# A change to a kernel

A Trainium2 kernel in Tile. Each change is traced through the code before it is run; then its result is given, and at the end why.

## The inputs

From the reference program:

~~~python
D_MODEL = 1024
BATCH = 1
SEQ = 256
DEPTH = 2
GRID_W = 64
CTX_LEN = 256
HEAD_DIM = 64
ROPE_BASE = 10000.0
RMS_EPS = 1e-6
GLA_HEADS = 4
GLA_DK = 32
GLA_DV = 64
GLA_LR = 16
GLA_NORMALIZER = 16.0
GLA_CHUNK = 64
DIFF_HEADS = 4
DIFF_HD = 64
DIFF_QB = 128
NA_HEADS = 4
NA_HD = 64
WIN_R = 8
WIN_C = 16
GLA_QK = GLA_HEADS * GLA_DK
GLA_V = GLA_HEADS * GLA_DV
DIFF_QK = DIFF_HEADS * 2 * DIFF_HD
DIFF_V = DIFF_HEADS * 2 * DIFF_HD
NA_W = NA_HEADS * NA_HD
MIX_WIDTH = GLA_V + DIFF_V + NA_W
IN_NAMES = ('gq', 'gk', 'gv', 'gg', 'gdf', 'gdb', 'dq', 'dk', 'dv', 'nq', 'nk', 'nv')
IN_SIZES = (GLA_QK, GLA_QK, GLA_V, GLA_V, GLA_LR, GLA_LR, DIFF_QK, DIFF_QK, DIFF_V, NA_W, NA_W, NA_W)
IN_COLS = sum(IN_SIZES)
FFN_DENSE = 2816
N_EXPERTS = 8
TOP_K = 2
FFN_EXPERT = 3584
N_DENSE = (DEPTH + 1) // 2
N_MOE = DEPTH // 2
kernel_name = 'hymba_gla_diff_natten_moe_prefix_dit'
_drawn_inputs = setup_inputs
def setup_inputs(seed: int = 0) -> dict:
    key = jax.random.key(seed)
    ks = jax.random.split(key, 24)
    f32 = jnp.float32
    nrm = lambda k, shape, s: jax.random.normal(k, shape, f32) * s
    D = D_MODEL
    return {
        'x': nrm(ks[0], (BATCH, SEQ, D), 1.0),
        'c': nrm(ks[1], (BATCH, D), 1.0),
        'ctx': nrm(ks[2], (BATCH, CTX_LEN, D), 1.0),
        'c_ctx': nrm(ks[3], (D,), 1.0),
        'w_mod': nrm(ks[4], (DEPTH, D, 6 * D), 0.5 * D ** -0.5),
        'b_mod': nrm(ks[5], (DEPTH, 6 * D), 0.01),
        'g_norm1': 1.0 + nrm(ks[6], (DEPTH, D), 0.1),
        'g_norm2': 1.0 + nrm(ks[7], (DEPTH, D), 0.1),
        'w_in': nrm(ks[8], (DEPTH, D, IN_COLS), D ** -0.5),
        'gla_w_dec_up': nrm(ks[9], (DEPTH, 2, GLA_LR, GLA_QK), GLA_LR ** -0.5),
        'gla_b_dec': nrm(ks[10], (DEPTH, 2, GLA_QK), 0.1),
        'gla_g_norm': 1.0 + nrm(ks[11], (DEPTH, GLA_DV), 0.1),
        'diff_lambda': nrm(ks[12], (DEPTH, 4, DIFF_HD), 0.1),
        'diff_g_norm': 1.0 + nrm(ks[13], (DEPTH, 2 * DIFF_HD), 0.1),
        'na_rpb': nrm(ks[14], (DEPTH, NA_HEADS, 2 * WIN_R - 1, 2 * WIN_C - 1), 0.1),
        'w_out': nrm(ks[15], (DEPTH, MIX_WIDTH, D), MIX_WIDTH ** -0.5),
        'w_ffn_gate': nrm(ks[16], (N_DENSE, D, FFN_DENSE), D ** -0.5),
        'w_ffn_up': nrm(ks[17], (N_DENSE, D, FFN_DENSE), D ** -0.5),
        'w_ffn_down': nrm(ks[18], (N_DENSE, FFN_DENSE, D), FFN_DENSE ** -0.5),
        'w_router': nrm(ks[19], (N_MOE, D, N_EXPERTS), D ** -0.5),
        'w_moe_gate': nrm(ks[20], (N_MOE, N_EXPERTS, D, FFN_EXPERT), D ** -0.5),
        'w_moe_up': nrm(ks[21], (N_MOE, N_EXPERTS, D, FFN_EXPERT), D ** -0.5),
        'w_moe_down': nrm(ks[22], (N_MOE, N_EXPERTS, FFN_EXPERT, D), FFN_EXPERT ** -0.5),
        'g_final': 1.0 + nrm(ks[23], (D,), 0.1),
    }
def setup_inputs(seed=0):
    import zlib
    import numpy as np
    out = dict(_drawn_inputs(seed))
    spreads = {}
    factors = {'b_mod': 3.014,
     'gla_b_dec': 6.884,
     'gla_g_norm': 3.104,
     'diff_lambda': 4.234,
     'na_rpb': 33.234}
    for name, (base, spread) in spreads.items():
        noise = np.random.default_rng([zlib.crc32(name.encode()), seed]).standard_normal(out[name].shape)
        drawn = base * np.exp(spread * noise) if base else spread * noise
        out[name] = __import__('jax').numpy.asarray(drawn.astype(out[name].dtype))
    for name, factor in factors.items():
        out[name] = (out[name] * factor).astype(out[name].dtype)
    return out
~~~

## The kernel

This version passes the check below. Parts that the changes do not touch are left out, as marked.

~~~python
import math
from contextlib import ExitStack
import numpy as np
import concourse.bass as bass
import concourse.tile as tile
from concourse import mybir
from concourse.bass import ds, ts
from concourse.masks import make_identity
from concourse._compat import with_exitstack
F32 = mybir.dt.float32
F32R = mybir.dt.float32r
U32 = mybir.dt.uint32
I32 = mybir.dt.int32
AF = mybir.ActivationFunctionType
ALU = mybir.AluOpType
AX = mybir.AxisListType
PSUM = bass.MemoryType.PSUM
P = 128
D = 1024
KD = 8
NL = 256
NT = 512
FD = 2816
FE = 3584
NE = 8
EPS = 1e-6
PRI = 1
FILLS = "21011010111002110010110011100|11|11100021101|00|2101101110212121110|2".split("|")
PF = (1, 3)
NBIG = 4
FB = 896
FK = FB // 128
CAPS = [P] * NBIG + [P // 2] * (NE - NBIG)
LN_EXP = "natural_log_exp_and_others"
C_GQ, C_GV, C_GD, C_DQ, C_DK, C_DV, C_NQ, C_NK, C_NV = 0, 256, 768, 800, 1312, 1824, 2336, 2592, 2848
TAB = {}
TAB_N = 0
# ... lines 38 to 41 left out
TAB_C = TAB["triu"][0]
TAB_D = TAB["scF"][0] - TAB_C
def host_consts():
    t = np.zeros((P, TAB_N), np.float32)
    def put(name, v):
        o, n = TAB[name]
        t[:, o:o + n] = np.asarray(v, np.float32).reshape(-1, n)
# ... lines 49 to 75 left out
    same = (p[:, None] // 64) == (p[None, :] // 64)
# ... lines 77 to 84 left out
):
    nc = tc.nc
    act = nc.scalar.activation
    tt = nc.vector.tensor_tensor
# ... lines 89 to 91 left out
    def f32(ap):
        return ap.bitcast(F32)
    const = ctx.enter_context(tc.tile_pool(name="const", bufs=1))
    ident = const.tile([P, P], F32, name="ident")
    make_identity(nc, ident)
    ones = const.tile([P, P], F32, name="ones")
    nc.vector.memset(ones, 1.0)
    eps_t = const.tile([P, 1], F32, name="eps_t")
    nc.vector.memset(eps_t, EPS)
    res = ctx.enter_context(tc.tile_pool(name="res", bufs=1))
    xT = res.tile([P, KD, NT], F32, name="xT")
    vT = const.tile([P, 2, P], F32, name="vT")
    modT = [const.tile([P, 48, 2], F32, name=f"modT{l}") for l in range(2)]
    Sz = const.tile([P, KD, 32], F32, name="Sz")
    nc.gpsimd.memset(Sz, 0.0)
    big = ExitStack()
    wk = big.enter_context(tc.tile_pool(name="wk", bufs=2))
    hp = big.enter_context(tc.tile_pool(name="hp", bufs=1))
    wp = big.enter_context(tc.tile_pool(name="wp", bufs=2))
    pmm = big.enter_context(tc.tile_pool(name="pmm", bufs=2, space=PSUM))
    ptp = big.enter_context(tc.tile_pool(name="ptp", bufs=2, space=PSUM))
    psc = big.enter_context(tc.tile_pool(name="psc", bufs=4, space=PSUM))
    def tmp(name):
        return wk.tile([P, 512], F32, tag="t", name=name, bufs=8)
    def bank(pool, name):
        return pool.tile([P, 512], F32, tag="b", name=name)
    def load_w(dram, kk, n):
        w32 = wp.tile([P, 2048], F32, tag="w32", name="w32", bufs=3)
        wh = wp.tile([P, 2048], F32R, tag="wh", name="wh", bufs=2)
        wl = wp.tile([P, 2048], F32R, tag="wl", name="wl", bufs=2)
        m = kk * n
        with tc.high_priority(offset=PRI):
            nc.sync.dma_start(w32[:, :m].rearrange("p (k n) -> p k n", n=n), dram)
            act(wh[:, :m], w32[:, :m], AF.Copy)
            tt(wl[:, :m], w32[:, :m], f32(wh[:, :m]), ALU.subtract)
        return (wh[:, :m].rearrange("p (k n) -> p k n", n=n),
                wl[:, :m].rearrange("p (k n) -> p k n", n=n))
    def mm3(ps, stat, mov, first, last):
        (sh, sl), (mh, ml) = stat, mov
        mm(ps, lhsT=sh, rhs=mh, start=first, stop=False)
        mm(ps, lhsT=sh, rhs=ml, start=False, stop=False)
        mm(ps, lhsT=sl, rhs=mh, start=False, stop=last)
# ... lines 134 to 149 left out
    sp = sps.enter_context(tc.tile_pool(name="sp", bufs=14))
    xld = []
    for t in range(4):
        xld.append(sp.tile([P, D], F32, tag="ld", name="xld"))
        nc.sync.dma_start(xld[t], (x if t < 2 else ctxt)[0, (t % 2) * P:(t % 2) * P + P, :])
    ssq0 = const.tile([P, 4], F32, name="ssq0")
    for t in range(4):
        jk = wp.tile([P, 1024], F32, tag="wmod", name="sqj", bufs=3)
# ... lines 158 to 176 left out
    sc_e = const.tile([P, 16], F32, name="sc_e")
# ... lines 178 to 182 left out
    def mod_finish(l, c0, ps, n):
        row = tmp("mrow")
        act(row[:, :n], ps[:, :n], AF.Copy)
        pt = bank(ptp, "ptmod")
        nq = n // P
        for q in range(nq):
            nc.tensor.transpose(pt[:, q * P:(q + 1) * P], row[:, q * P:(q + 1) * P], ident)
        mt = modT[l][:, c0 // P:c0 // P + nq, :]
        nc.vector.reduce_sum(mt, pt[:, :n].rearrange("p (q g s) -> p q s g", g=4, s=32)[:, :, 0:2, :], axis=AX.X)
        tt(mt, mt, bmT[l][:, c0 // P:c0 // P + nq].unsqueeze(2).to_broadcast([P, nq, 2]), ALU.add)
    def mod_cols(l, c0, n, pool=None):
        ps = bank(psc, "psmod")
        for k0 in (0, 4):
            if pool:
                w32 = pool.tile([P, D], F32, tag="ld", name="wmod0")
            else:
                w32 = wp.tile([P, 1024], F32, tag="wmod", name="wmod", bufs=3)
# ... lines 200 to 206 left out
    Amod = const.tile([P, 2, 2, KD, 2], F32, name="Amod")
    def make_A(l, n, ks=(0, 2, 4, 6)):
        g = (g1T if n == 0 else g2T)[l]
        o = 8 if n == 0 else 32
        for k in ks:
            a = Amod[:, l, n, k:k + 2]
            nc.vector.tensor_scalar_add(a, modT[l][:, o + k:o + k + 2, :], 1.0)
            tt(a, a, g[:, k:k + 2].unsqueeze(2).to_broadcast([P, 2, 2]), ALU.mult)
    def sumsq(acc, k, W):
        sq = tmp("sq")
        dst = acc[0] if k == 0 else sq
        act(dst[:, :W], xT[:, k, :W], AF.Square)
        if k == KD - 1:
            acc.append(sq)
        elif k:
            tt(acc[0][:, :W], acc[0][:, :W], sq[:, :W], ALU.add)
    def norm_rstd(acc, W):
        ps = bank(psc, "psn")
        for i in range(2):
            mm(ps[:, :W], lhsT=ones, rhs=acc[i][:, :W], start=i == 0, stop=i == 1)
        r = tmp("rstd")
        act(r[:, :W], ps[:, :W], AF.Ln, bias=eps_t, scale=1.0 / D)
        act(r[:, :W], r[:, :W], AF.Exp, scale=-0.5)
        return r
    def h_tiles():
        return (hp.tile([P, KD, NT], F32R, tag="hH", name="hH"),
                hp.tile([P, KD, NT], F32R, tag="hL", name="hL"))
    def norm_mod(l, n, r, W, h, ks=range(KD)):
        hH, hL = h
        o = 0 if n == 0 else 24
        for k in ks:
            t = tmp("nt")
            for s in range(W // NL):
                cs = slice(s * NL, s * NL + NL)
                sh = modT[l][:, o + k, s:s + 1]
                stt(t[:, cs], xT[:, k, cs], Amod[:, l, n, k, s:s + 1], r[:, cs], op0=ALU.mult, op1=ALU.mult)
                act(hH[:, k, cs], t[:, cs], AF.Identity, bias=sh)
                stt(hL[:, k, cs], t[:, cs], sh, f32(hH[:, k, cs]), op0=ALU.add, op1=ALU.subtract)
    def tb(name, src=None, base=0):
        o, n = TAB[name]
        return (src if src is not None else tab)[:, o - base:o - base + n]
    flip = [0]
    def copy_bal(dst, src, scale=None):
        flip[0] ^= 1
        if flip[0]:
            act(dst, src, AF.Copy, scale=1.0 if scale is None else scale)
        elif scale is None:
            nc.vector.tensor_copy(dst, src)
        else:
            nc.vector.tensor_scalar_mul(dst, src, scale)
    def win(l, c0, n):
        return w_in[l, :, c0:c0 + n].rearrange("(k p) n -> p k n", p=P)
    class FirstProj:
        def __init__(self, l, W):
            self.l, self.W = l, W
        def load(self):
            g32 = tmp("g32")[:, :256]
            g = wk.tile([P, 512], F32R, tag="t", name="gdw", bufs=8)
            nc.sync.dma_start(g32.rearrange("p (k n) -> p k n", n=32), win(self.l, C_GD, 32))
            gv = g.rearrange("p (k s n) -> p k s n", s=2, n=32)
            g3 = g32.rearrange("p (k n) -> p k n", n=32)
            act(gv[:, :, 0], g3, AF.Copy)
            tt(gv[:, :, 1], g3, f32(gv[:, :, 0]), ALU.subtract)
            self.ws = [g.rearrange("p (k n) -> p k n", n=64), load_w(win(self.l, C_GQ, 256), KD, 256)]
            self.ps = [bank(psc, "psp"), bank(pmm, "psp"), bank(pmm, "psp")]
        def load_v(self):
            self.wv = load_w(win(self.l, C_GV, 256), KD, 256)
        def run(self, h, ks):
            for k in ks:
                for j in range(2):
                    mm(self.ps[0][:64, :], lhsT=self.ws[0][:, k, :], rhs=h[j][:, k, :], start=k == 0 and j == 0, stop=k == KD - 1 and j == 1)
                for i, wc in ((1, self.W), (2, NT)):
                    m0, w = (i - 1) * P, self.ws[1]
                    mm3(self.ps[i][:, :wc], (w[0][:, k, m0:m0 + P], w[1][:, k, m0:m0 + P]),
                        (h[0][:, k, :wc], h[1][:, k, :wc]), k == 0, k == KD - 1)
        def out(self, dsts):
            for i, (d, n) in enumerate(zip(dsts, (64, P, P))):
                copy_bal(d[:n], self.ps[i][:n, :d.shape[1]])
# ... lines 285 to 303 left out
    def proj_tok(l, h, c0, ncols, tiles, dst, w0=None):
        hH, hL = h
        for b0 in range(0, ncols, 256):
            w = w0 or load_w(win(l, c0 + b0, 256), KD, 256)
            for t in tiles:
                ps = bank(pmm, "psq")
                for k in range(KD):
                    mm3(ps[:, :256], (hH[:, k, t * P:(t + 1) * P], hL[:, k, t * P:(t + 1) * P]),
                        (w[0][:, k, :], w[1][:, k, :]), k == 0, k == KD - 1)
                copy_bal(dst[:, t, b0:b0 + 256], ps[:, :256])
    def gla(l, h, fp, gqk, gv, gg, qdt, kit, stl, fill):
        full = l == 0
        QW = NT if full else NL
# ... lines 317 to 343 left out
        for d in range(2):
# ... lines 345 to 361 left out
            dec = wk.tile([P, 8], F32, tag="gdec", name="gdec")
# ... lines 363 to 384 left out
            S = None
            st = {}
            us = {}
            for tp in ((2, 0) if d == 0 else (2, 0)):
# ... lines 389 to 399 left out
                for n in order:
# ... lines 401 to 411 left out
                    S = Sn
# ... lines 413 to 416 left out
        for t in qt:
            parts = []
            for d in range(2):
# ... lines 420 to 424 left out
                am = (wk.tile([P, 512], F32, tag="att", name="gat", bufs=4) if d == 0 else tmp("gatb")).rearrange("p (h n) -> p h n", n=P)
# ... lines 426 to 432 left out
        for t in qt:
# ... lines 434 to 448 left out
            ss = wk.tile([P, 4], F32, tag="gss", name="gss")
# ... lines 450 to 458 left out
    def gla_mix(l, gg, mixH, mixL):
        for t in range(4 if l == 0 else 2):
            pt = bank(ptp, "pto")
            for j in range(2):
                nc.tensor.transpose(pt[:, j * P:(j + 1) * P], gg[:, t, j * P:(j + 1) * P], ident)
            pv = pt[:, :256].rearrange("p (j n) -> p j n", n=P)
            cs = slice(t * P, (t + 1) * P)
            act(mixH[:, 0:2, cs], pv, AF.Copy, scale=ggT[l])
            stt(mixL[:, 0:2, cs], pv, ggT[l], f32(mixH[:, 0:2, cs]), op0=ALU.mult, op1=ALU.subtract)
    def softmax_rows(ps, W, nsum, pe, col):
        mx = wk.tile([P, 1], F32, tag="mx", name="mx", bufs=6)
        nc.vector.tensor_reduce(mx, ps[:, :W], axis=AX.X, op=ALU.max, negate=True)
        act(pe[:, :W], ps[:, :W], AF.Exp, bias=mx, accum_out=nsum[:, col:col + 1])
    def transpose_keys(dst, qi, src, nk):
        pt = bank(ptp, "ptp")
        for kc in range(nk):
            nc.tensor.transpose(pt[:, kc * P:(kc + 1) * P], src[:, kc * P:(kc + 1) * P], ident)
        for j in range(0, nk, 2):
            copy_bal(dst[j // 2][:, :, qi * P:(qi + 1) * P],
                     pt[:, j * P:(j + 2) * P].rearrange("p (k n) -> p k n", n=P))
    def scores(name, q, k, W, q0, k0):
        ps = [bank(psc, name) for _ in range(2)]
        for m in range(2):
            r = slice(64 * m, 64 * m + 64)
            mm(ps[m][:, :W], lhsT=q[r, q0:q0 + P], rhs=k[r, k0:k0 + W], start=True, stop=True)
        return ps
    def rope(z, h0):
        pr = bank(psc, "psr")
        for j in range(2):
            mm(pr[:, j * NL:(j + 1) * NL], lhsT=tb("rot"), rhs=z[:, h0 + j, :NL], start=True, stop=True)
        t1 = tmp("rt1").rearrange("p (j n) -> p j n", n=NL)
        t2 = tmp("rt2").rearrange("p (j n) -> p j n", n=NL)
        tt(t1, z[:, h0:h0 + 2, :NL], tb("cos").unsqueeze(1).to_broadcast([P, 2, NL]), ALU.mult)
        tt(t2, pr.rearrange("p (j n) -> p j n", n=NL), tb("sin").unsqueeze(1).to_broadcast([P, 2, NL]), ALU.mult)
        tt(z[:, h0:h0 + 2, :NL], t1, t2, ALU.add)
    def diff(l, dq, dk, dv, heads, fill):
        for h in heads:
            for s in range(2 if l == 0 else 1):
                k0 = 0 if s == 0 else NL
                W = NT - k0
                nk = W // P
                aT = [wk.tile([P, 512], F32, tag="att", name="aT", bufs=4).rearrange("p (k n) -> p k n", n=NL)
                      for _ in range(nk // 2)]
                for qi in range(2):
                    pe = []
                    sm = wk.tile([P, 2], F32, tag="sm", name="sm", bufs=4)
# ... lines 505 to 527 left out
    def na_bias_load(l):
        nb = zp.tile([P, 2, 4, 4, 64], F32, tag="z5", name="nbias")
        base = rpb[l]
        for qi in range(2):
            for rr in range(2):
                for h in range(4):
                    src = bass.AP(base.tensor, base.offset + h * 465 + (4 + 2 * qi + rr) * 31 - 48,
                                  [[1, 64], [31, 4], [1, 64]])
                    nc.gpsimd.dma_start(nb[64 * rr:64 * rr + 64, qi, h], src)
        return nb
    def na_bias_mask(nb):
        nmask = tmp("nmask")
        nc.scalar.dma_start(nmask, k_tab[:, TAB["namask"][0]:TAB["namask"][0] + 512])
        bias = []
        for qi in range(2):
            bv = nb[:, qi].rearrange("p h r c -> p h (r c)")
            stt(bv, bv, 1.0, nmask[:, qi * NL:(qi + 1) * NL].unsqueeze(1).to_broadcast([P, 4, NL]),
                op0=ALU.mult, op1=ALU.add)
            bias.append(bv)
        return bias
    def na(l, nq, nk_, nv, bias, fill):
        began = False
        for s in range(2 if l == 0 else 1):
            k0 = 0 if s == 0 else NL
            W = NT - k0
            nk = W // P
            for hp_ in range(2):
                aTs = [[wk.tile([P, 512], F32, tag="att", name="nT", bufs=4).rearrange("p (k n) -> p k n", n=NL)
                        for _ in range(nk // 2)] for _ in range(2)]
                for qi in range(2):
                    ps2 = scores("psn_", nq[:, hp_], nk_[:, hp_], W, s * NL + qi * P, k0)
                    for hh in range(2):
# ... lines 560 to 562 left out
                        sm = wk.tile([P, 2], F32, tag="sm", name="smn", bufs=4)
# ... lines 564 to 579 left out
    def residual(ps, l, g0, m, W):
        for s in range(W // NL):
            cs = slice(s * NL, s * NL + NL)
            stt(xT[:, m, cs], ps[:, cs], modT[l][:, g0 + m, s:s + 1], xT[:, m, cs], op0=ALU.mult, op1=ALU.add)
    def mixer(l, h, fp, fill):
        nonlocal zp
        W = NT if l == 0 else NL
        zs = ExitStack()
        zr = ExitStack()
        zp = zs.enter_context(tc.tile_pool(name="zp", bufs=1, reuse_waits="tile"))
        zq = zr.enter_context(tc.tile_pool(name="zq", bufs=1, side="right", reuse_waits="tile"))
        gqk = zp.tile([P, W + NT], F32, tag="z0", name="gqk")
        gv = zp.tile([P, 4, 256], F32, tag="z1", name="gv")
        gg = zp.tile([P, W // P, 256], F32, tag="z2", name="gg")
        dq = zp.tile([P, 4, W], F32, tag="dq", name="dq")
        qdt = zp.tile([P, 2, W], F32, tag="z3", name="qdt")
        st0 = zp.tile([P, 7, 256], F32, tag="z5", name="st0")
        dk = zq.tile([P, 4, NT], F32, tag="dk", name="dk")
        dv = zq.tile([P, 4, NT], F32, tag="dv", name="dv")
        kit = zq.tile([P, 2, W], F32, tag="z4", name="kit")
        st1 = zq.tile([P, 7 if l == 0 else 6, 256], F32, tag="z6", name="st1")
# ... lines 601 to 617 left out
        nq = zp.tile([P, 2, W], F32, tag="z0", name="nq")
        nk_ = zp.tile([P, 2, NT], F32, tag="z3", name="nk")
        nv = zp.tile([P, 4, 256], F32, tag="z1", name="nv")
# ... lines 621 to 628 left out
        mH = hp.tile([P, KD, NT], F32R, tag="hH", name="mH")
        mL = hp.tile([P, KD, NT], F32R, tag="hL", name="mL")
        def split(ks):
            for k in ks:
                sv = dq[:, k - 2, :W] if k < 6 else nq[:, k - 6, :W]
                act(mH[:, k, :W], sv, AF.Copy)
                tt(mL[:, k, :W], sv, f32(mH[:, k, :W]), ALU.subtract)
# ... lines 636 to 656 left out
    def ffn(h, fill):
        hH, hL = h
        fs = ExitStack()
        fp = fs.enter_context(tc.tile_pool(name="fp", bufs=12))
        acc = None
        for f0, f1 in ((0, 12), (12, 22)):
            gs = []
            for fb in range(f0, f1, 2):
                wg = load_w(wf_g[0, :, fb * P:(fb + 2) * P].rearrange("(k p) n -> p k n", p=P), KD, 256)
                wu = load_w(wf_u[0, :, fb * P:(fb + 2) * P].rearrange("(k p) n -> p k n", p=P), KD, 256)
                for fi in range(2):
# ... lines 668 to 676 left out
                    gh = fp.tile([P, NT], F32R, tag="gh", name="gh")
                    gl = fp.tile([P, NT], F32R, tag="gl", name="gl")
# ... lines 679 to 696 left out
    def filler(todo, plan):
        plan = list(plan)
        def fill():
            for _ in range(int(plan.pop(0)) if plan else 0):
                if todo:
                    todo.pop(0)()
        return fill
    def pool(name, bufs=1, **kw):
        return ctx.enter_context(tc.tile_pool(name=name, bufs=bufs, reuse_waits="tile", **kw))
# ... lines 706 to 709 left out
    def open_ring():
        nonlocal mr32, wr, tab2
        mr32 = pool("mr32", 1, side="right")
        wr = mr32.tile([P, KD, 32], F32, name="wr")
        nc.gpsimd.memset(wr, 0.0)
        nc.gpsimd.dma_start(wr[:, :, 0:NE], w_router[0].rearrange("(k p) e -> p k e", p=P))
        tab2 = mr32.tile([P, TAB_D], F32, name="tab2")
        nc.gpsimd.dma_start(tab2, k_tab[:, TAB_C:TAB_C + TAB_D])
    def ring_tile(nm):
        return mr32.tile([P, 2048], F32, tag=nm, name="e32")
    def convert(i, w32, dram, kk, n, pl):
        wh = pl.tile([P, 2048], F32R, tag="wh", name="eh")
        wl = pl.tile([P, 2048], F32R, tag="wl", name="el")
# ... lines 723 to 730 left out
        st = 4 if i < 8 else (2 if i in (NE * 42 - 2, NE * 42 - 1) else 8)
        h3 = wh.rearrange("p (b n) -> p b n", n=256)
        l3 = wl.rearrange("p (b n) -> p b n", n=256)
        for a in range(0, 8, st):
            b = slice(a, a + st)
            act(h3[:, b], w[:, b], AF.Copy)
            tt(l3[:, b], w[:, b], f32(h3[:, b]), ALU.subtract)
        return wh, wl
    def prefetch(i):
        nonlocal mpr
        if i == 0:
            mpr = pool("mpr", 2, side="right")
        ready[i] = convert(i, ring_tile(f"r{i}"), wm_g[0, 0, i * 512:(i + 1) * 512, 0:512].rearrange("(k p) n -> p k n", p=P), 4, 512, mpr)
    zp = None
    pr = bank(psc, "psr")
# ... lines 746 to 751 left out
    def start_mods(k0):
        mod_cols(0, P * k0, 256, sp)
        mod_cols(0, D + P * k0, 256, sp)
# ... lines 755 to 766 left out
    lamc = const.tile([P, 2], F32, name="lamc")
# ... lines 768 to 770 left out
    lsum = const.tile([P, 4], F32, name="lsum")
# ... lines 772 to 777 left out
    gdl = const.tile([P, 2], F32, name="gdl")
# ... lines 779 to 781 left out
    tabp = big.enter_context(tc.tile_pool(name="tabp", bufs=1))
    tab = tabp.tile([P, TAB_C], F32, name="tab")
    nc.sync.dma_start(tab, k_tab[:, 0:TAB_C])
    mskF = tabp.tile([P, 2, P], U32, name="mskF")
    nc.sync.dma_start(mskF, k_mask)
    todo = [lambda j=j: mod_cols(0, 256 * j, 256) for j in range(8, 24)]
    todo += [lambda j=j: mod_cols(1, 256 * j, 256) for j in range(24)]
    acc = mixer(0, h, fp, filler(todo, FILLS[0]))
    make_A(0, 1)
# ... lines 791 to 796 left out
    acc = ffn(h, filler(todo, FILLS[2]))
    tc.keep_in_program_order(nc.scalar.preload_act_table_set(LN_EXP))
    make_A(1, 0)
    fill = filler(todo, FILLS[3])
# ... lines 801 to 820 left out
    mp = pool("mp")
    mpc = pool("mpc")
    mp2 = pool("mp2")
    mpw = pool("mpw")
    mp3 = pool("mp3")
    pgu = pool("pgu", 1, space=PSUM)
    pdn = pool("pdn", 1, space=PSUM)
    pmt = pool("pmt", 2, space=PSUM)
    slots = {"w": lambda: mpw.tile([P, 2048], F32, tag="w32", name="e32"),
             "c": lambda: mpc.tile([P, 2048], F32, tag="w32", name="e32"),
             "xh": lambda: mp.tile([P, 2048], F32, tag="xeH0", name="e32"),
             "xl": lambda: mp.tile([P, 2048], F32, tag="xeL0", name="e32"),
             "xt": lambda: mp2.tile([P, 2048], F32, tag="xtk", name="e32"),
             "y": lambda: mp2.tile([P, 2048], F32, tag="y", name="e32"),
             "xc": lambda: xT[:, :, NL:NT]}
    first = ["r0", "r1", "r2", "w", "c", "r0", "r1", "xh", "xl", "xt", "y", "r2", "xc"]
    ring = ["w", "c", "r0", "r1", "xh", "xl", "xt", "y", "r2", "xc"]
    until = {"xc": 36, "xt": 42, "y": 42, "xh": 62, "xl": 62}
    htH = mp.tile([P, 2, D], F32R, name="htH")
    htL = mp.tile([P, 2, D], F32R, name="htL")
    S = mp.tile([P, 2, NE, P], F32R, name="S")
    gates = mp.tile([P, 2, NE], F32, name="gates")
    posm = mp.tile([P, 2, NE], F32, name="posm")
    lg = mp.tile([P, 2, NE], F32, name="lg")
    sel = mp.tile([P, 2, NE], F32, name="sel")
    sc1 = mp.tile([P, 4], F32, name="sc1")
    cnt = mp.tile([P, NE], F32, name="cnt")
    posp = mp.tile([P, 2, NE], F32, name="posp")
    gatp = mp.tile([P, 2, NE], F32, name="gatp")
    perm = mp.tile([P, NE, NE], F32, name="perm")
    base = mp.tile([P, NE], F32, name="base")
    ordi = mp.tile([P, NE], I32, name="ordi")
    cnti = mp.tile([P, 1], I32, name="cnti")
    ssq = mp.tile([P, 2], F32, name="ssq")
    rank = mp2.tile([P, 2, NE, 2, NE], F32, name="rank")
    lgT = mp2.tile([P, NL], F32, name="lgT")
    plg = bank(pmt, "plg")
    for k in range(KD):
        g = 32 * (k % 4)
        mm(plg[g:g + 32, :NL], lhsT=wr[:, k, :], rhs=xT[:, k, NL:NT], start=k < 4, stop=k >= 4, skip_group_check=True)
    act(lgT, plg[:, :NL], AF.Copy)
    plt = bank(pmt, "plt")
    for t in range(2):
        nc.tensor.transpose(plt[:, t * P:(t + 1) * P], lgT[:, t * P:(t + 1) * P], ident)
    hts = []
    hpt = []
    for q in range(2):
        for t in range(2):
            if q == 0:
                hpt.append(pgu.tile([P, 2, 512], F32, tag="pg" if t == 0 else "pu", name="pht"))
            pt = hpt[t][:, q]
            for k in range(4):
                nc.tensor.transpose(pt[:, k * P:(k + 1) * P], xT[:, 4 * q + k, NL + t * P:NL + (t + 1) * P], ident)
            hts.append((t, slice(q * 512, (q + 1) * 512), pt))
    nc.vector.reduce_sum(lg, plt[:, 0:2 * P].rearrange("p (t g s) -> p t s g", g=4, s=32)[:, :, 0:NE, :], axis=AX.X)
    a0 = lg.unsqueeze(2).to_broadcast([P, 2, NE, NE])
# ... lines 877 to 883 left out
    def split_h(i0, n):
        for t, cs, pt in hts[i0:i0 + n]:
            tc.keep_in_program_order(act(htH[:, t, cs], pt, AF.Copy))
            tc.keep_in_program_order(tt(htL[:, t, cs], pt, f32(htH[:, t, cs]), ALU.subtract))
    split_h(0, 1)
    ppos = bank(pmt, "ppos")
    mm(ppos[:, 0:16], lhsT=tb("triu", tab2, TAB_C), rhs=sel.rearrange("p t e -> p (t e)"), start=True, stop=False,
       skip_group_check=True)
    mm(ppos[:, 8:16], lhsT=ones, rhs=sel[:, 0, :], start=False, stop=True, skip_group_check=True)
    stt(posm, ppos[:, 0:16].rearrange("p (t e) -> p t e", e=NE), 1.0, sel, op0=ALU.add, op1=ALU.mult)
    def onehots(e0, n, pos):
        return tt(S[:, :, e0:e0 + n, :], tb("iota", tab2, TAB_C).rearrange("p (a b n) -> p a b n", a=1, b=1).to_broadcast([P, 2, n, P]),
           pos[:, :, e0:e0 + n].unsqueeze(3).to_broadcast([P, 2, n, P]), ALU.is_equal)
    def onehots_twice():
        n = NE - NBIG
        it = tb("iota", tab2, TAB_C)[:, 0:P // 2].rearrange("p (a b n) -> p a b n", a=1, b=1).to_broadcast([P, n, 2, P // 2])
        for t in range(2):
            tt(S[:, t, NBIG:NE, :].rearrange("p e (d n) -> p e d n", d=2), it,
               posp[:, t, NBIG:NE].rearrange("p (e a b) -> p e a b", a=1, b=1).to_broadcast([P, n, 2, P // 2]), ALU.is_equal)
    tc.keep_in_program_order(onehots(0, 1, posm))
    split_h(1, 3)
    nc.vector.reduce_max(sc1[:, 0:2], lg, axis=AX.X)
# ... lines 906 to 911 left out
    xtk = mp2.tile([P, 2, D], F32, tag="xtk", name="xtk")
    ga2b, y32, gfb, ga2s = xT[:, 0:4, NL:NT], xT[:, 4:8, NL:NT], xT[:, 0:4, 0:NL], xT[:, 6:8, 0:NL]
    def part(ap, o):
        return ap[:, 2 * o:2 * o + 2]
    def half(ap):
        return ap.rearrange("p (a n) -> p a n", n=NL)
    def order_experts():
        pcnt = bank(pmt, "pcnt")
        for t in range(2):
            mm(pcnt[:, 0:NE], lhsT=ones, rhs=sel[:, t, :], start=t == 0, stop=t == 1)
        nc.vector.tensor_copy(cnt, pcnt[:, 0:NE])
        key = mp.tile([P, NE], F32, name="key")
        nc.vector.tensor_copy(key, cnt)
        nc.vector.memset(key[:, 0:1], 2.0 * NL)
        rk = mp.tile([P, NE, 2, NE], F32, name="rk")
# ... lines 927 to 931 left out
        rank1 = mp.tile([P, NE], F32, name="rank1")
# ... lines 933 to 936 left out
        for src, dst in ((posm, posp), (gates, gatp)):
            w = mp.tile([P, 2, NE, NE], F32, tag="pw", name="pw")
# ... lines 939 to 941 left out
    def order_index():
        i8 = tb("iota", tab2, TAB_C)[:, 0:NE]
        capr = tb("cap", tab2, TAB_C)
        w = mp.tile([P, 2, NE, NE], F32, tag="pw", name="pw")
        o = mp.tile([P, NE], F32, name="o")
# ... lines 947 to 952 left out
        over = mp.tile([P, NE], F32, name="over")
        tt(over, cnt, base, ALU.subtract)
        ov = mp.tile([P, 1], F32, name="ov")
# ... lines 956 to 959 left out
    def load_order():
        for p in range(1, NE):
            which[p] = nc.values_load(ordi[0:1, p:p + 1], engines=(mybir.EngineType.SP,), min_val=0, max_val=NE - 1)
    def add_x():
        for t in range(2):
            for q in range(2):
                pt = bank(pmt, "pxt")
                for k in range(4):
                    nc.tensor.transpose(pt[:, k * P:(k + 1) * P], xT[:, 4 * q + k, t * P:(t + 1) * P], ident)
                cs = slice(q * 512, (q + 1) * 512)
                tt(xtk[:, t, cs], xtk[:, t, cs], pt, ALU.add)
    def row_bc(dst, col):
        for q in range(2):
            pt = bank(pmt, "pbc")
            for k in range(4):
                mm(pt[:, k * P:(k + 1) * P], lhsT=col(4 * q + k).to_broadcast([P, P]), rhs=ident, start=True, stop=True)
            copy_bal(part(dst, q), half(pt))
    def slot32(i):
        if i < len(first):
            nm = first[i]
        else:
            nm = ring.pop(0)
            while i >= until.get(nm, i + 1):
                nm = ring.pop(0)
            ring.append(nm)
        return slots[nm]() if nm in slots else ring_tile(nm)
    def load_e(dram, kk, n):
        i = n_load[0]
        n_load[0] += 1
        wh, wl = ready[i] if i in ready else convert(i, slot32(i), dram, kk, n, (mpr, mpr, mpc)[i % 3])
        return wh.rearrange("p (k n) -> p k n", n=n), wl.rearrange("p (k n) -> p k n", n=n)
    def xe_tiles(g):
        return [mp.tile([P, KD, 256], F32R, tag=f"xe{c}{g}", name=f"xe{c}") for c in "HL"]
# ... lines 993 to 1006 left out
    def gather_small():
        n = (NE - NBIG) * (P // 2)
        xs = mp.tile([P, KD, n], F32, tag="xeH1", name="xs")
        for m in range(0, KD, 2):
            pt = bank(pmt, "pga")
            for mi in range(2):
                for i, (src, t) in enumerate(((htH, 0), (htL, 0), (htH, 1), (htL, 1))):
                    mm(pt[:, mi * n:(mi + 1) * n], lhsT=src[:, t, (m + mi) * P:(m + mi + 1) * P],
                       rhs=S[:, t, NBIG:NE, 0:P // 2], start=i == 0, stop=i == 3)
            copy_bal(xs[:, m:m + 2, :], pt.rearrange("p (m n) -> p m n", n=n))
        return xs
    def gate_up(w_ap, xe, j, ps):
        for half in range(2):
            w = load_e(w_ap[half * 512:(half + 1) * 512, j * 512:(j + 1) * 512].rearrange("(k p) n -> p k n", p=P), 4, 512)
            for k in range(4):
                mm3(ps, (xe[0][:, 4 * half + k, :], xe[1][:, 4 * half + k, :]), (w[0][:, k, :], w[1][:, k, :]),
                    half == 0 and k == 0, half == 1 and k == 3)
        return ps
    def act_mul(pg, pu):
        g = mp2.tile([P, 512], F32, tag="eg", name="eg", bufs=2)
        act(g, pg, AF.Silu)
        tt(g, g, pu, ALU.mult)
        return g
    def g_T(g):
        pt = bank(pmt, "pgt")
        for q in range(4):
            nc.tensor.transpose(pt[:, q * P:(q + 1) * P], g[:, q * P:(q + 1) * P], ident)
        gh = mp2.tile([P, 4, P], F32R, tag="gth", name="gth", bufs=2)
        gl = mp2.tile([P, 4, P], F32R, tag="gtl", name="gtl", bufs=2)
        pv = pt.rearrange("p (q n) -> p q n", n=P)
        act(gh, pv, AF.Copy)
        tt(gl, pv, f32(gh), ALU.subtract)
        return gh, gl
    NJ = FE // 512
    def down(w_ap, gt, j, pds):
        for half in range(2):
            w = load_e(w_ap[j * 512 + half * 256:j * 512 + (half + 1) * 256, :].rearrange("(k p) n -> p k n", p=P), 2, D)
            for k in range(2):
                q = 2 * half + k
                for (sh, mh, a, z) in ((0, 0, True, False), (0, 1, False, False), (1, 0, False, True)):
                    for o in range(2):
                        mm(pds[o], lhsT=gt[sh][:, q, :], rhs=w[mh][:, k, o * 512:(o + 1) * 512],
                           start=a and j == 0 and q == 0, stop=z and j == NJ - 1 and q == 3)
    def down_cols(w_ap, gt, pds, o):
        r0 = (NJ - 1) * 512
        w = load_e(w_ap[r0:r0 + 512, o * 512:(o + 1) * 512].rearrange("(k p) n -> p k n", p=P), 4, 512)
        for q in range(4):
            mm3(pds[o], (gt[0][:, q, :], gt[1][:, q, :]), (w[0][:, q, :], w[1][:, q, :]), False, q == 3)
    def scatter_pre(Sf, gate_col):
        pt = bank(pmt, "pst")
        for t in range(2):
            nc.tensor.transpose(pt[:, t * P:(t + 1) * P], f32(Sf(t)), ident)
        for t in range(2):
            mm(pt[:, 256:257], lhsT=f32(Sf(t)), rhs=gate_col(t), start=t == 0, stop=t == 1)
        ST = mp2.tile([P, 256], F32R, tag="ST", name="ST", bufs=2)
        nc.vector.tensor_copy(ST, pt[:, 0:256])
        gs = mp.tile([P, 1], F32, tag="gs", name="gs", bufs=2)
        nc.vector.tensor_copy(gs, pt[:, 256:257])
        return ST, gs, mp2.tile([P, 2, D], F32R, tag="y", name="yHL")
    def scatter_half(sc, pds, o, first=False):
        ST, gs, yHL = sc
        yo = part(y32, o)
        cs = slice(o * 512, (o + 1) * 512)
        yH, yL = yHL[:, 0, cs], yHL[:, 1, cs]
        stt(yo, half(pds[o]), gs, part(ga2b, o), op0=ALU.mult, op1=ALU.mult)
        act(half(yH), yo, AF.Copy)
        tt(half(yL), yo, half(f32(yH)), ALU.subtract)
        for t in range(2):
            py = bank(pmt, "py")
            mm(py, lhsT=ST[:, t * P:(t + 1) * P], rhs=yH, start=True, stop=False)
            mm(py, lhsT=ST[:, t * P:(t + 1) * P], rhs=yL, start=False, stop=True)
            if first:
                copy_bal(xtk[:, t, cs], py)
            else:
                tt(xtk[:, t, cs], xtk[:, t, cs], py, ALU.add)
    def expert(xe, wg, wu, wd, Sf, gate_col, tail, hooks=None, first=False, end=None):
        pds = None
        prev = None
        pgs, pus = [pgu.tile([P, 2, 512], F32, tag=tag, name=tag) for tag in ("pg", "pu")]
        for j in range(NJ):
            pg = gate_up(wg, xe, j, pgs[:, j % 2])
            if prev is not None:
                gt = g_T(prev)
            elif tail:
                tail[0]()
            pu = gate_up(wu, xe, j, pus[:, j % 2])
            g = act_mul(pg, pu)
            if prev is not None:
                if pds is None:
                    pds = [pdn.tile([P, 512], F32, tag=f"pd{o}", name="pd") for o in range(2)]
                down(wd, gt, j - 1, pds)
            elif tail:
                tail[1]()
            prev = g
            for f in (hooks or {}).get(j, ()):
                f()
        last = []
        def t0():
            last.append(g_T(prev))
        def t1():
            if end:
                tc.keep_in_program_order(nc.scalar.preload_act_table_set(LN_EXP))
                sc = scatter_pre(Sf, gate_col)
                new_xg()
                for o in range(2):
                    down_cols(wd, last[0], pds, o)
                    scatter_half(sc, pds, o)
                    end(o)
                return
            down(wd, last[0], NJ - 1, pds)
            sc = scatter_pre(Sf, gate_col)
            for o in range(2):
                scatter_half(sc, pds, o, first)
        return t0, t1
    def load_raw(dram, kk, n):
        i = n_load[0]
        n_load[0] += 1
        w32 = slot32(i)
        assert len(w32.shape) == 2
        wv = w32[:, :kk * n].rearrange("p (k n) -> p k n", n=n)
        nc.sync.dma_start(wv, dram)
        return wv
    def expert_small(xs, wg, wu, wd, e, tail, hooks, end=None):
        H = P // 2
        xv = xs[:, :, (e - NBIG) * H:(e - NBIG + 1) * H]
        pd = [None]
        HB = FB // 2
        NB = FE // FB
        def g_Ts(g):
            pt = bank(pmt, "pgt")
            for q in range(FK):
                nc.tensor.transpose(pt[:, q * H:(q + 1) * H], g[0:H, q * P:(q + 1) * P], ident[0:H, 0:H])
            gt = mp2.tile([P, FK, H], F32, tag="gts", name="gts")
            copy_bal(gt, pt[:, 0:FK * H].rearrange("p (q n) -> p q n", n=H))
            return gt
        def down_s(gt, j):
            if pd[0] is None:
                pd[0] = pdn.tile([P, 512], F32, tag=f"pd{e % 2}", name="pds")
            for q0 in range(0, FK, 2):
                kn = min(2, FK - q0)
                r0 = j * FB + q0 * P
                w = load_raw(wd[r0:r0 + kn * P, :].rearrange("(k p) n -> p k n", p=P), kn, D)
                for k in range(kn):
                    q = q0 + k
                    for o in range(2):
                        mm(pd[0][H * o:H * o + H, :], lhsT=gt[:, q, :], rhs=w[:, k, o * 512:(o + 1) * 512],
                           start=j == 0 and q == 0, stop=j == NB - 1 and q == FK - 1, skip_group_check=True)
        prev = None
        for j in range(NB):
            ps = pgu.tile([P, 2, 512], F32, tag=("pg", "pu")[j % 2], name="pgs")
            for c in range(KD // 2):
                ws = [load_raw(w_ap[c * 256:(c + 1) * 256, j * FB:(j + 1) * FB].rearrange("(k p) n -> p k n", p=P), 2, FB)
                      for w_ap in (wg, wu)]
                for k in range(2):
                    kk = 2 * c + k
                    for b in range(2):
                        for o in range(2):
                            mm(ps[H * o:H * o + H, b, 0:HB], lhsT=xv[:, kk, :], rhs=ws[o][:, k, b * HB:(b + 1) * HB],
                               start=kk == 0, stop=kk == KD - 1, skip_group_check=True)
                if c == 1:
                    if prev is not None:
                        gt = g_Ts(prev)
                    elif tail:
                        tail[0]()
            g = mp2.tile([P, FB], F32, tag="es", name="es")
            for b in range(2):
# ... lines 1173 to 1175 left out
            if prev is not None:
                down_s(gt, j - 1)
            elif tail:
                tail[1]()
            prev = g
            for f in (hooks or {}).get(j, ()):
                f()
        last = []
        def t0():
            last.append(g_Ts(prev))
        def t1():
            if end:
                tc.keep_in_program_order(nc.scalar.preload_act_table_set(LN_EXP))
                new_xg()
            down_s(last[0], NB - 1)
            pt = bank(pmt, "pst")
            for t in range(2):
                nc.tensor.transpose(pt[:, t * P:(t + 1) * P], f32(S[:, t, e, :]), ident)
            for t in range(2):
                mm(pt[:, 256:257], lhsT=f32(S[:, t, e, :]), rhs=gatp[:, t, e:e + 1], start=t == 0, stop=t == 1)
            ST = mp2.tile([P, 256], F32, tag="ST", name="STs", bufs=2)
            nc.vector.tensor_copy(ST, pt[:, 0:256])
            gs = mp.tile([P, 1], F32, tag="gs", name="gs", bufs=2)
            nc.vector.tensor_copy(gs, pt[:, 256:257])
            yo = part(y32, e % 2)
            stt(yo, half(pd[0]), gs, ga2s, op0=ALU.mult, op1=ALU.mult)
            for t in range(2):
                pys = []
                for o in range(2):
                    py = bank(pmt, "py")
                    mm(py, lhsT=ST[H * o:H * o + H, t * P:(t + 1) * P], rhs=yo[H * o:H * o + H], start=True, stop=True)
                    pys.append(py)
                for o in range(2):
                    cs = slice(o * 512, (o + 1) * 512)
                    tt(xtk[:, t, cs], xtk[:, t, cs], pys[o], ALU.add)
            if end:
                for o in range(2):
                    end(o)
        return t0, t1
    xg = None
    def new_xg():
        nonlocal xg
        xg = mp.tile([P, 2, D], F32, tag="xeH0", name="xg")
    ssq4 = mp.tile([P, 2, 2], F32, name="ssq4")
    junk = xT[:, 4:6, 0:NL]
    def square(o):
        for t in range(2):
            xo = half(xtk[:, t, o * 512:(o + 1) * 512])
            act(junk, xo, AF.Square, accum_out=ssq4[:, t, o:o + 1])
            tt(half(xg[:, t, o * 512:(o + 1) * 512]), xo, part(gfb, o), ALU.mult)
    def finish():
        tt(ssq, ssq4[:, :, 0], ssq4[:, :, 1], ALU.add)
        act(ssq, ssq, AF.Ln, bias=eps_t, scale=1.0 / D)
        act(ssq, ssq, AF.Exp, scale=-0.5)
        for t in range(2):
            for o in range(2):
                cs = slice(o * 512, (o + 1) * 512)
                xo = xg[:, t, cs]
                if o == 0:
                    act(xo, xo, AF.Copy, scale=ssq[:, t:t + 1])
                else:
                    nc.vector.tensor_scalar_mul(xo, xo, ssq[:, t:t + 1])
                (nc.scalar if o == 0 else nc.sync).dma_start(out[0, t * P:(t + 1) * P, cs], xo)
    def gather_at(e, n, xe, o=0):
        return gather(lambda t: S[:, t, e:e + n, :].rearrange("p e n -> p (e n)"), n * P, xe, o)
    xes = {}
    x01 = xe_tiles(1)
    gather_at(0, 1, x01)
    def gather_pair():
        xes[2] = gather_at(2, 2, xe_tiles(0))
    def gather_rest():
        xes[NBIG] = gather_small()
    def stack_ga2():
        for o in range(2):
            hs = slice(64 * o, 64 * o + 64)
            nc.vector.tensor_copy(ga2s[hs], part(ga2b, o)[hs])
    plan = {(0, 1): [order_experts], (0, 2): [order_index, lambda: onehots(1, 1, posp)], (0, 4): [lambda: gather_at(1, 1, x01, P), load_order],
            (0, 6): [lambda: row_bc(ga2b, lambda k: modT[1][:, 40 + k, 0:1])],
            (1, 1): [lambda: onehots(2, 2, posp)], (1, 4): [gather_pair],
            (2, 3): [add_x], (2, 5): [stack_ga2],
            (3, 1): [onehots_twice], (3, 4): [gather_rest],
            (4, 3): [lambda: row_bc(gfb, lambda k: gfT[:, k:k + 1])]}
    tail = None
    for e in range(NE):
        if e == 0:
            ws = [w[0, 0] for w in (wm_g, wm_u, wm_d)]
        else:
            ws = [w[0, ds(which[e], 1)].rearrange("o a b -> (o a) b") for w in (wm_g, wm_u, wm_d)]
        hooks = {j: f for (ee, j), f in plan.items() if ee == e}
        if e >= NBIG:
            tail = expert_small(xes[NBIG], *ws, e, tail, hooks, square if e == NE - 1 else None)
            continue
        xe, h = (x01, e * P) if e < 2 else (xes[2], (e - 2) * P)
        xv = (xe[0][:, :, h:h + P], xe[1][:, :, h:h + P])
        gt_ = gates if e == 0 else gatp
        tail = expert(xv, *ws, lambda t, e=e: S[:, t, e, :], lambda t, e=e, g=gt_: g[:, t, e:e + 1], tail, hooks, e == 0)
    tail[0]()
    tail[1]()
    finish()
    cv = nc.values_load(cnti[0:1, 0:1], min_val=0, max_val=NL)
    with tc.If(cv > 0):
        pc = mp3.tile([P, 2], F32, name="pc")
        gc = mp3.tile([P, 2], F32, name="gc")
        bc = mp3.tile([P, 1], F32, name="bc")
        S2 = mp3.tile([P, 2, P], F32R, name="S2")
        xe2 = xe_tiles(1)
        for blk in range(2):
            with tc.For_i(0, NE, 1) as ei:
# ... lines 1284 to 1287 left out
                for t in range(2):
                    ts_(S2[:, t, :], tb("iota", tab2, TAB_C), pc[:, t:t + 1], None, op0=ALU.is_equal)
                gather(lambda t: S2[:, t, :], P, xe2)
                xv = (xe2[0][:, :, 0:P], xe2[1][:, :, 0:P])
                sq_ = lambda w: w[0, ds(ei, 1)].rearrange("o a b -> (o a) b")
                for f in expert(xv, sq_(wm_g), sq_(wm_u), sq_(wm_d), lambda t: S2[:, t, :], lambda t: gc[:, t:t + 1], None):
                    f()
        new_xg()
        for o in range(2):
            square(o)
        finish()
_INS = ['x', 'c', 'ctx', 'c_ctx', 'w_mod', 'b_mod', 'g_norm1', 'g_norm2', 'w_in', 'gla_w_dec_up', 'gla_b_dec',
        'gla_g_norm', 'diff_lambda', 'diff_g_norm', 'na_rpb', 'w_out', 'w_ffn_gate', 'w_ffn_up', 'w_ffn_down',
        'w_router', 'w_moe_gate', 'w_moe_up', 'w_moe_down', 'g_final']
_OUTS = [((1, 256, 1024), 'float32')]
def kernel(**inputs):
# ... lines 1304 to 1312 left out
    for name, v in vals.items():
        a = _np.ascontiguousarray(v)
        arrays[f"in_{name}_dram"] = a
        args.append(nc.dram_tensor(f"in_{name}_dram", a.shape, _mybir.dt.from_np(a.dtype), kind="ExternalInput").ap())
    for i, (shape, dtype) in enumerate(_OUTS):
        dt = _mybir.dt.from_np(_np.dtype(dtype))
        args.append(nc.dram_tensor(f"out_{i}_dram", shape, dt, kind="ExternalOutput").ap())
# ... lines 1320 to 1325 left out
~~~

## The check

Each version is built for the chip and then run in the instruction-level simulator with its race detector on. The run must end, and the outputs must be finite and agree with the reference within bounds. A version can fail by a data race, a semaphore race, a deadlock, NaN or inf, wrong values, a read of memory that it has not written, or a refusal by the build. The simulator fills memory that was never written with NaN and refuses most reads of bytes that still belong to an earlier tile. Tile gives a tile its slot at its first write; tiles of one tag take their slots in the order in which the code first writes them, while other ready work may be reordered; a deadlock over slots is found when the kernel is built.

## Change 1, to the kernel above

~~~diff
--- before.py
+++ after.py
@@ -828,6 +828,11 @@
     pmt = pool("pmt", 2, space=PSUM)
     slots = {"w": lambda: mpw.tile([P, 2048], F32, tag="w32", name="e32"),
              "c": lambda: mpc.tile([P, 2048], F32, tag="w32", name="e32"),
+             "mh": lambda: mpr.tile([P, 2048], F32, tag="wh", name="e32"),
+             "ml": lambda: mpr.tile([P, 2048], F32, tag="wl", name="e32"),
+             "ch": lambda: mpc.tile([P, 2048], F32, tag="wh", name="e32"),
+             "cl": lambda: mpc.tile([P, 2048], F32, tag="wl", name="e32"),
+             "xm": lambda: mp.tile([P, 2048], F32, tag="xeL1", name="e32"),
              "xh": lambda: mp.tile([P, 2048], F32, tag="xeH0", name="e32"),
              "xl": lambda: mp.tile([P, 2048], F32, tag="xeL0", name="e32"),
              "xt": lambda: mp2.tile([P, 2048], F32, tag="xtk", name="e32"),
@@ -1153,6 +1158,8 @@
                            start=j == 0 and q == 0, stop=j == NB - 1 and q == FK - 1, skip_group_check=True)
         prev = None
         for j in range(NB):
+            if e == NBIG and j == 1:
+                ring.extend(["mh", "ml", "mh", "ml", "ch", "cl", "xm"])
             ps = pgu.tile([P, 2, 512], F32, tag=("pg", "pu")[j % 2], name="pgs")
             for c in range(KD // 2):
                 ws = [load_raw(w_ap[c * 256:(c + 1) * 256, j * FB:(j + 1) * FB].rearrange("(k p) n -> p k n", p=P), 2, FB)
@@ -1199,18 +1206,20 @@
             nc.vector.tensor_copy(gs, pt[:, 256:257])
             yo = part(y32, e % 2)
             stt(yo, half(pd[0]), gs, ga2s, op0=ALU.mult, op1=ALU.mult)
+            keep = tc.keep_in_program_order if end else lambda i: i
+            pys = {}
+            if end:
+                spare = [pgu.tile([P, 2, 512], F32, tag=tag, name="py") for tag in ("pg", "pu")]
             for t in range(2):
-                pys = []
                 for o in range(2):
-                    py = bank(pmt, "py")
+                    py = spare[o][:, t] if end else bank(pmt, "py")
                     mm(py, lhsT=ST[H * o:H * o + H, t * P:(t + 1) * P], rhs=yo[H * o:H * o + H], start=True, stop=True)
-                    pys.append(py)
+                    pys[t, o] = py
                 for o in range(2):
                     cs = slice(o * 512, (o + 1) * 512)
-                    tt(xtk[:, t, cs], xtk[:, t, cs], pys[o], ALU.add)
+                    keep(tt(xtk[:, t, cs], xtk[:, t, cs], pys[t, o], ALU.add))
             if end:
-                for o in range(2):
-                    end(o)
+                end()
         return t0, t1
     xg = None
     def new_xg():
@@ -1218,11 +1227,14 @@
         xg = mp.tile([P, 2, D], F32, tag="xeH0", name="xg")
     ssq4 = mp.tile([P, 2, 2], F32, name="ssq4")
     junk = xT[:, 4:6, 0:NL]
-    def square(o):
+    def squares():
         for t in range(2):
-            xo = half(xtk[:, t, o * 512:(o + 1) * 512])
-            act(junk, xo, AF.Square, accum_out=ssq4[:, t, o:o + 1])
-            tt(half(xg[:, t, o * 512:(o + 1) * 512]), xo, part(gfb, o), ALU.mult)
+            for o in range(2):
+                act(junk, half(xtk[:, t, o * 512:(o + 1) * 512]), AF.Square, accum_out=ssq4[:, t, o:o + 1])
+        for t in range(2):
+            for o in range(2):
+                cs = slice(o * 512, (o + 1) * 512)
+                tc.keep_in_program_order(tt(half(xg[:, t, cs]), half(xtk[:, t, cs]), part(gfb, o), ALU.mult))
     def finish():
         tt(ssq, ssq4[:, :, 0], ssq4[:, :, 1], ALU.add)
         act(ssq, ssq, AF.Ln, bias=eps_t, scale=1.0 / D)
@@ -1263,7 +1275,7 @@
             ws = [w[0, ds(which[e], 1)].rearrange("o a b -> (o a) b") for w in (wm_g, wm_u, wm_d)]
         hooks = {j: f for (ee, j), f in plan.items() if ee == e}
         if e >= NBIG:
-            tail = expert_small(xes[NBIG], *ws, e, tail, hooks, square if e == NE - 1 else None)
+            tail = expert_small(xes[NBIG], *ws, e, tail, hooks, squares if e == NE - 1 else None)
             continue
         xe, h = (x01, e * P) if e < 2 else (xes[2], (e - 2) * P)
         xv = (xe[0][:, :, h:h + P], xe[1][:, :, h:h + P])
@@ -1272,6 +1284,7 @@
     tail[0]()
     tail[1]()
     finish()
+    ring[:] = [nm for nm in ring if nm in ("w", "c", "r0", "r1", "r2")]
     cv = nc.values_load(cnti[0:1, 0:1], min_val=0, max_val=NL)
     with tc.If(cv > 0):
         pc = mp3.tile([P, 2], F32, name="pc")
@@ -1293,8 +1306,7 @@
                 for f in expert(xv, sq_(wm_g), sq_(wm_u), sq_(wm_d), lambda t: S2[:, t, :], lambda t: gc[:, t:t + 1], None):
                     f()
         new_xg()
-        for o in range(2):
-            square(o)
+        squares()
         finish()
 _INS = ['x', 'c', 'ctx', 'c_ctx', 'w_mod', 'b_mod', 'g_norm1', 'g_norm2', 'w_in', 'gla_w_dec_up', 'gla_b_dec',
         'gla_g_norm', 'diff_lambda', 'diff_g_norm', 'na_rpb', 'w_out', 'w_ffn_gate', 'w_ffn_up', 'w_ffn_down',
~~~

### Trace

1. The hunks in order.
 - `slots` gains "mh", "ml" (pool mpr, tags wh/wl), "ch", "cl" (mpc, tags wh/wl) and "xm" (mp, tag xeL1), each [P, 2048] F32.
 - `expert_small` at e == 4, j == 1 extends `ring` with seven names, mh and ml twice.
 - The tail of `expert_small` with `end` set puts `py` into two pgu tiles (tags pg, pu) instead of pmt banks, keeps the adds in order, and calls `end()` once.
 - `square(o)` becomes `squares()`: four Squares, then four kept multiplies.
 - The e loop passes `squares`; after `finish()` the ring is cut to w, c, r0, r1, r2; the If body calls `squares()`.

2. Sizes. The tags wh and wl hold [P, 2048] F32R tiles, 8 KiB per partition, and the new tiles are the same size. xeL1 comes from `xe_tiles(1)`: [P, KD, 256] F32R = 8*256*4 = 8192 bytes. "xm" is also 8192. The tag maximum does not grow, so SBUF space stays put. The pgu tiles are [P, 2, 512], two banks each, same tags and shape. PSUM: pgu 4 banks, pdn 2, pmt 2, total 8, unchanged.

3. Do mpr and mpc have the depths the ring presumes? `mpr = pool("mpr", 2, side="right")` gives two slots of wh and of wl; mpc has one of each (default bufs=1). Hence mh twice and ch once. The rotation `(mpr, mpr, mpc)[i % 3]` matches. `mpr` is assigned through nonlocal in prefetch, before the lambdas are called. Closed.

4. Who last uses the wh/wl slots? Experts 0 to 3 use `load_e`; experts 4 and up use `load_raw` only. Expert 3's tail calls `down(wd, last[0], NJ - 1, pds)` through `load_e`. In `expert_small` for e = 4, j = 0, `tail[0]` runs at c == 1 and `tail[1]()` runs after the g tile, still in j = 0. So the last `load_e` writes to mpr/mpc come before j == 1. Ring extension at the top of j = 1 therefore follows all wh/wl allocations until the If. Each later tile waits for the releases of the earlier, whose readers are already issued. No cycle from that.

5. Does "xm" clash with x01 or xe2? Tag xeL1 is held by `x01[1]`, used by experts 0 and 1 (`e < 2`). `xe_tiles(0)` holds xeH0/xeL0 for experts 2 and 3. xeH1 is reused by `xs`, live through expert 7, and the ring does not name xeH1. xeL1 has no reader after expert 1. Closed. In the If, `xe2 = xe_tiles(1)` takes xeH1 and xeL1 after all raw readers; it allocates anew. Good.

6. Now `slot32` with the extension. `until` retires xh and xl at 62 and others earlier. Load count: expert 0..3 use per j 2+2 gate/up, plus 2 down: 7*6 = 42 each. 4*42 = 168 loads by the end of expert 3's tail. At that point xc, xt, y, xh, xl are dropped as met: `while i >= until.get(nm, i + 1)` pops on. Left are w, c, r0, r1, r2 in some rotation, five names. After extension twelve entries, with mh/ml repeated. No name has `until`, so the loop ends at once. `ring.pop(0)`/append rotates: mh, ml, mh, ml, ch, cl, xm, then w and so on. Each name's reuse distance is the full cycle per slot, mh alternates two slots. Fine.

7. `load_raw` asserts `len(w32.shape) == 2`: new tiles are [P, 2048]. Sizes: gate loads kn=2, FB=896: 1792 columns; down 2*1024 = 2048 or 1024. Within the tile. The views are F32 and mm uses F32 `gt`, `xv` operands. The tile dtype differs from earlier F32R tiles of the same tag, but the tag shares bytes. The passing code already puts F32 `e32` in xeH0, whose tile in `xe_tiles` is F32R; so the shared-tag mix builds. That shows the builder accepts the mix.

8. Does the tail of expert 7 collide with xg? `new_xg` takes tag xeH0 (mp). xeH0 as weight slot "xh" retired at 62, and then expert 2/3's xe. It is not in the extension. Closed.

9. `spare` allocates pg and pu tiles in expert 7's t1. Expert 7 has NB = 3584/896 = 4 steps: j = 0 pg, 1 pu, 2 pg, 3 pu. The j = 2 and j = 3 gates' readers (g built from ps, hidden lines) are issued inside the loop, before t1. `g_Ts(prev)` reads SBUF g. So pg/pu are released before the spare writes. First write order: spare[0][:, 0] (pg), then spare[1][:, 0] (pu), then t = 1 of each. One slot per tag; no wait on anything later. Closed.

10. Matmul into `spare[o][:, t]`: [P, 512] fp32, one bank each, start=True stop=True; lhsT [64, 128] and rhs [64, 512] at partitions 64*o, as before. `yo[H * o:...]` is `part(y32, e%2)`, [P, 2, 256], unchanged from the previous call. out [P,512] against rhs [64,2,256] as before. The two o values are different row tiles (rows 0-63, 64-127): the Trainium skill page on PSUM says different row tiles must not write one bank at once. Here spare[0][:, t] and spare[1][:, t] are different banks, and within pg t = 0 and t = 1 are both row tile 0 and different banks. Safe. The read of spare[o][:, 0] by VectorE while PE writes [:, 1] concerns another bank.

11. `keep` returns whichever: for the non-end case the identity. `tt` returns the instruction, as `split_h` uses it so. `pys[t, o]` filled before read. Python names `spare` only used if end. Closed.

12. `keep_in_program_order` cycles? Kept instructions in order: preload LN_EXP (ScalarE), then four adds on DVE, then four multiplies. Their inputs: the adds need py matmuls, needing yo, needing pd[0], needing down_s of the last g. All earlier in program order. The multiplies write xg, slot xeH0, whose previous holders' readers are experts 2 and 3. `gfb` was written by the hook at (4, 3). No kept instruction waits on a later one.

13. `junk = xT[:, 4:6, 0:NL]`: four Squares on ScalarE write it; tile tracking orders them. `gfb` is xT[:, 0:4, 0:NL], `ga2s` xT[:, 6:8]; disjoint. `ssq4[:, t, o:o+1]` covers all four columns. AF.Square under the preloaded LN_EXP set: as in the old order, the Square follows the preload. xtk is final: in the order of code the Squares come after all four adds. Same result as before, and `xg = xtk * gfb` is done before `finish`.

14. The If path: does the ring still hold enough? `ring[:] = [...]` keeps w, c, r0, r1, r2; load_e in the If takes n_load > 168, converts from those raw slots into mpr/mpc wh/wl. If the raw names mh remained, the raw and converted tiles could share a slot; the cut prevents it. `squares()` there is called after `new_xg()`; no `end` argument. The Square placement and keeps inside the If trace within the block. `finish` reads ssq4. The multiplies kept inside the If follow earlier kept ones outside in program order.

15. A possible deadlock with the ring order over queues: all raw loads go on `nc.sync`, in slot order. Extended order at j = 1 begins with what stands at the front (five old), then mh and the rest. The DMA into mh waits on matmuls of expert 3's last down tiles. Those matmuls rely on loads issued earlier on the same queue. Same-tag first writes keep program order. No cycle.

16. Weighing. The riskiest access is raw weights in wh/wl slots; it closes with `tail[1]()` falling in j = 0 ahead of `if e == NBIG and j == 1`, and the ring cut before the If. The spare banks close by single-slot order and distinct banks. `convert`'s hidden lines and the hidden act lines at the g tile do not touch this. No fault emerges; the forecast is a pass.

Verdict before the run: it passes the check (chance of passing: 87 in 100).

### Result

The version passed the check. It also gave the right result on a Trainium2 chip.

## Why change 1 passed

A near version deadlocked:

~~~text
DeadlockException: Deadlock detected!
Tile eh_13434 (needed by I-13437, InstActivation from kernel.py::736) is waiting for a slot of tag 'wh' of pool 'mpc' (bufs=1); all of that tag's slots are held by e32_13433.
If the tiles on a line above must be live at the same time, raise bufs= for their tag or give some of them another tag.
  line 1331, in kernel: with _tile.TileContext(nc) as tc:
~~~

From that version to this one:

~~~diff
--- before.py
+++ after.py
@@ -1285,4 +1285,5 @@
     tail[1]()
     finish()
+    ring[:] = [nm for nm in ring if nm in ("w", "c", "r0", "r1", "r2")]
     cv = nc.values_load(cnti[0:1, 0:1], min_val=0, max_val=NL)
     with tc.If(cv > 0):
~~~

The riskiest place is the overflow path under `tc.If(cv > 0)`. There `expert` calls `load_e`, and `convert(i, slot32(i), dram, kk, n, (mpr, mpr, mpc)[i % 3])` needs a raw tile plus a `wh` and a `wl` tile at once. If `slot32` picks the name "ch", the raw tile takes the only `wh` slot of `mpc`. When `i % 3` also picks `mpc`, `eh` waits for that slot, which frees only after the conversion that reads the raw tile.

The near version shows this: `eh_13434`, needed by an InstActivation, waits for 'wh' of 'mpc' (bufs=1), held by `e32_13433`. The adjacent numbers make it likely that both belong to one load. Its only difference is the missing `ring[:] = [nm for nm in ring if nm in ("w", "c", "r0", "r1", "r2")]`, which leaves raw names whose slots are disjoint from `wh`/`wl`.

Before the If the names are safe. They join the ring at `e == NBIG and j == 1`, after expert 3's tail, and experts 4 to 7 use `load_raw`, which converts nothing. The deciding rule, that a tile waits while a live tile holds its tag's slot, is in the message; the overlap is in the code.

The trace in hindsight. The forecast was right. Step 14 decided it: it named the cut of the ring before the If. Its "could share a slot" is false: the near version's message shows a wait for the slot and a deadlock.

Step 6 has two slips. "168 loads by the end of expert 3's tail" omits expert 4's eight raw loads at j = 0, made before `tail[1]()`, so the counter stands at 176. "mh, ml, mh, ml, ch, cl, xm, then w" reverses the order: `extend` appends, so the five old names come first, as step 15 says.

Step 9 rested on the left-out readers of `ps`. The pass agrees with what it said of the spare banks, and with what step 12 said of order; the chip run gave right values.

To carry over. When idle slots of conversion tags are lent out as raw load buffers, check every later path that still converts, a rarely taken If included: the raw source must not hold the slot that its own converted tile needs.
